# A change to a kernel

A Trainium2 kernel in Tile. Each change is traced through the code before it is run; then its result is given, and at the end why.

## The inputs

From the reference program:

~~~python
D_MODEL = 2048
BATCH = 1
SEQ = 256
DEPTH = 2
CHUNK = 64
Q_BLOCK = 128
CONV_DIM = D_MODEL
CONV_WIDTH = 31
N_HEADS = 16
QK_NOPE = 128
QK_ROPE = 64
QK_HEAD = QK_NOPE + QK_ROPE
V_HEAD = 128
MLA_DIM = N_HEADS * V_HEAD
Q_LORA = 512
KV_LORA = 512
ROPE_THETA = 10000.0
EPS = 1e-6
IN_SIZES = (CONV_DIM, CONV_DIM, CONV_DIM, Q_LORA, KV_LORA, QK_ROPE, MLA_DIM, D_MODEL, D_MODEL)
IN_DIM = 3 * CONV_DIM + Q_LORA + KV_LORA + QK_ROPE + MLA_DIM + 2 * D_MODEL
kernel_name = "hybrid_conformer_mla_gated_merge"
_drawn_inputs = setup_inputs
def setup_inputs(seed: int = 0) -> dict:
    key = jax.random.key(seed)
    ks = jax.random.split(key, 24)
    f32 = jnp.float32
    def nrm(k, shape, scale):
        return jax.random.normal(k, shape, f32) * scale
    def gain(k, shape):
        return 1.0 + 0.02 * jax.random.normal(k, shape, f32)
    x = jax.random.normal(ks[0], (BATCH, SEQ, D_MODEL), f32)
    offsets = jax.random.randint(ks[1], (BATCH, 1), 0, 1024, dtype=jnp.int32)
    positions = offsets + jnp.arange(SEQ, dtype=jnp.int32)[None, :]
    return {
        "x": x,
        "positions": positions,
        "norm_g": gain(ks[2], (DEPTH, D_MODEL)),
        "w_in": nrm(ks[3], (DEPTH, D_MODEL, IN_DIM), D_MODEL ** -0.5),
        "conv_w": nrm(ks[4], (DEPTH, CONV_WIDTH, CONV_DIM), CONV_WIDTH ** -0.5),
        "conv_b": nrm(ks[5], (DEPTH, CONV_DIM), 0.02),
        "conv_ln_g": gain(ks[6], (DEPTH, CONV_DIM)),
        "conv_ln_b": nrm(ks[7], (DEPTH, CONV_DIM), 0.02),
        "q_a_g": gain(ks[8], (DEPTH, Q_LORA)),
        "w_uq": nrm(ks[9], (DEPTH, Q_LORA, N_HEADS * QK_HEAD), Q_LORA ** -0.5),
        "kv_a_g": gain(ks[10], (DEPTH, KV_LORA)),
        "w_ukv": nrm(ks[11], (DEPTH, KV_LORA, N_HEADS * (QK_NOPE + V_HEAD)), KV_LORA ** -0.5),
        "q_norm_g": gain(ks[12], (DEPTH, QK_HEAD)),
        "k_norm_g": gain(ks[13], (DEPTH, QK_HEAD)),
        "w_proj_conv": nrm(ks[14], (DEPTH, CONV_DIM, D_MODEL), CONV_DIM ** -0.5),
        "w_proj_mla": nrm(ks[15], (DEPTH, MLA_DIM, D_MODEL), MLA_DIM ** -0.5),
        "w_out": nrm(ks[16], (DEPTH, D_MODEL, D_MODEL), D_MODEL ** -0.5),
    }
def setup_inputs(seed=0):
    import zlib
    import numpy as np
    out = dict(_drawn_inputs(seed))
    spreads = {}
    factors = {'norm_g': 6.338,
     'conv_b': 4.653,
     'conv_ln_g': 8.0,
     'conv_ln_b': 8.0,
     'q_a_g': 8.0,
     'kv_a_g': 8.0,
     'q_norm_g': 8.0,
     'k_norm_g': 8.0}
    for name, (base, spread) in spreads.items():
        noise = np.random.default_rng([zlib.crc32(name.encode()), seed]).standard_normal(out[name].shape)
        drawn = base * np.exp(spread * noise) if base else spread * noise
        out[name] = __import__('jax').numpy.asarray(drawn.astype(out[name].dtype))
    for name, factor in factors.items():
        out[name] = (out[name] * factor).astype(out[name].dtype)
    return out
~~~

## The kernel

This version passes the check below. Parts that the changes do not touch are left out, as marked.

~~~python
from collections import deque
from contextlib import ExitStack
import numpy as np
import concourse.bass as bass
import concourse.tile as tile
from concourse import mybir
from concourse._compat import with_exitstack
from concourse.masks import make_identity
F32 = mybir.dt.float32
F32R = mybir.dt.float32r
I32 = mybir.dt.int32
AF = mybir.ActivationFunctionType
ALU = mybir.AluOpType
AX = mybir.AxisListType
PSUM = bass.MemoryType.PSUM
P = 128
T = 2
SEQ = 256
D = 2048
NCT = D // P
DEPTH = 2
CONV_W = 31
PAD = CONV_W - 1
N_HEADS = 16
NOPE = 128
ROPE = 64
HALF = ROPE // 2
QK = NOPE + ROPE
# ... lines 29 to 36 stand in the diff
O_A, O_GLU, O_CGATE = 0, D, 2 * D
O_DOWN = 3 * D
O_MGATE = O_DOWN + DOWN
# ... lines 40 to 50 stand in the diff
    pi = Fraction(
        "3.14159265358979323846264338327950288419716939937510582097494459230781640628620899"
    )
    rest, out = 1 / (2 * pi), []
    for i in range(REVOLUTION_PIECES):
        unit = Fraction(1, 1 << (12 * (i + 1)))
        n = int(rest / unit)
        out.append(float(n * unit))
        rest -= n * unit
    return out
def blocks_of_layer():
    s = {"win": [], "wuq": [], "wukv": [], "wpc": [], "wpm": [], "wo": []}
    for _, n in DOWN_BLOCKS:
        s["win"].append(n)
    s["win"] += [512] * 24
    s["wuq"] = [2 * QK] * NPAIR
    s["wukv"] = [2 * (NOPE + VH)] * NPAIR
    for w in ("wpc", "wpm", "wo"):
# ... lines 69 to 75 stand in the diff
    layer_c = pool("layer_c", 1)
    raw_p = pool("raw", 3)
    split_p = pool("split", 3)
    big = pool("big", 6)
    uv_p = pool("uv", 9)
    work = pool("work", 1)
    work2 = pool("work2", 2)
    wide_p = pool("wide", 4)
    small = pool("small", 2)
    dram = pool("dram", 1, space=bass.MemoryType.DRAM)
    acc_p = pool("acc", 4, space=PSUM)
    tp_p = pool("tp", 2, space=PSUM)
    s_p = pool("s", 1, space=PSUM)
    x1_dram = dram.tile([T, P, D], F32, name="x1_dram")
    streams = {"win": (win, 16), "wuq": (wuq, 4), "wukv": (wukv, 4), "wpc": (wpc, 16), "wpm": (wpm, 16), "wo": (wo, 16)}
    taken = {}
    pieces, splits = [], []
    def plan(layer, stream):
        ap, nk = streams[stream]
        i, at = taken.get((layer, stream), (0, 0))
        n = blocks_of_layer()[stream][i]
        mine = []
        for g in range(nk // KG):
            size = P * KG * n
            pieces.append((ap[layer, at : at + size].rearrange("(p k c) -> p k c", p=P, k=KG), n))
            at += size
            for h in range(KG // KS):
                splits.append((len(pieces) - 1, h, n))
# ... lines 104 to 118 stand in the diff
            return
        piece, h, n = splits[i]
        load(piece)
        r = loaded[piece][:, h * KS : (h + 1) * KS, :]
        hi = split_p.tile([P, KS, n], F32R, tag="hi", name=f"hi{i}")
        lo = split_p.tile([P, KS, n], F32R, tag="lo", name=f"lo{i}")
        with tc.high_priority(offset=SPLIT_SOONER):
            nc.scalar.copy(hi, r)
            nc.vector.tensor_sub(lo, r, hi.bitcast(F32))
        done[i] = hi, lo
        for a in range(1, LOAD_AHEAD + 1):
            load(piece + a)
    attn, fill = deque(), deque()
    budget = {"fill": 0.0, "rate": 0.0}
    def background():
        if attn:
            attn.popleft()()
        budget["fill"] = min(budget["fill"] + budget["rate"], 4.0)
# ... lines 137 to 146 stand in the diff
            (f[1] if isinstance(f, tuple) else f)()
    def product(planned, stat, evacuate):
        nk, n, mine = planned
        pts = [acc_p.tile([P, 512], F32, tag="acc", name=f"acc{mine[0]}_{t}") for t in range(T)]
        for j, i in enumerate(mine):
            for a in range(SPLIT_AHEAD + 1):
                split(i + a)
            hi, lo = done[i]
            for t in range(T):
                for kk in range(KS):
                    k = j * KS + kk
                    sh, sl = stat(k, t)
                    first, last = k == 0, k == nk - 1
                    nc.tensor.matmul(pts[t][:, :n], sh, hi[:, kk, :], start=first, stop=False)
                    nc.tensor.matmul(pts[t][:, :n], sh, lo[:, kk, :], start=False, stop=False)
                    nc.tensor.matmul(pts[t][:, :n], sl, hi[:, kk, :], start=False, stop=last)
# ... lines 163 to 167 left out
    def stat_of(hi, lo):
        return lambda k, t: (hi[:, k, t * P : (t + 1) * P], lo[:, k, t * P : (t + 1) * P])
    def rsqrt(y, ms):
        shape = list(ms.shape)
        t = (wide_p if shape[-1] > 8 else work).tile(shape, F32, tag="w" if shape[-1] > 8 else f"rsq{shape[-1]}", name="rsq_t")
        yi, ti = y.bitcast(I32), t.bitcast(I32)
        nc.vector.tensor_scalar(ti, ms.bitcast(I32), 1, None, op0=ALU.logical_shift_right)
        nc.vector.tensor_scalar(yi, ti, -1.0, RSQRT_SEED, op0=ALU.mult, op1=ALU.add)
        for _ in range(3):
            nc.vector.tensor_mul(t, y, y)
            nc.vector.scalar_tensor_tensor(t, t, -0.5, ms, op0=ALU.mult, op1=ALU.mult)
            nc.vector.scalar_tensor_tensor(y, t, 1.5, y, op0=ALU.add, op1=ALU.mult)
    def rms_factor(out_ap, sums, n):
        ms = small.tile(list(sums.shape), F32, tag=f"ms{sums.shape[-1]}", name="ms")
        nc.vector.tensor_scalar(ms, sums, 1.0 / n, EPS, op0=ALU.mult, op1=ALU.add)
        rsqrt(out_ap, ms)
    ident = const.tile([P, P], F32, name="ident")
# ... lines 185 to 198 stand in the diff
        n = T * HALF
        invf_t = const.tile([P, HALF], F32, name="invf_t")
        nc.gpsimd.dma_start(invf_t, invf.partition_broadcast(P))
        pos_t = const.tile([P, T], I32, name="pos_t")
        nc.gpsimd.dma_start(pos_t, pos)
        posf = const.tile([P, T], F32, name="posf")
        nc.vector.tensor_copy(posf, pos_t)
        ang = const.tile([P, T, HALF], F32, name="ang")
        for t in range(T):
            nc.vector.tensor_scalar(ang[:, t, :], invf_t, posf[:, t : t + 1], None, op0=ALU.mult)
        ah = const.tile([P, T, HALF], F32R, name="ang_hi")
        nc.vector.tensor_copy(ah, ang)
        al = const.tile([P, T, HALF], F32, name="ang_lo")
        nc.vector.tensor_sub(al, ang, ah.bitcast(F32))
        turn = const.tile([P, T, HALF], F32, name="turn")
        whole = const.tile([P, T, HALF], F32, name="whole")
        frac = const.tile([P, T, HALF], F32, name="frac")
        big_half = 1.5 * 2.0**23
        def reduce_to(dst, src, scale):
            nc.vector.tensor_scalar(whole, src, scale, big_half, op0=ALU.mult, op1=ALU.add)
            nc.vector.tensor_scalar(whole, whole, -big_half, None, op0=ALU.add)
            nc.vector.scalar_tensor_tensor(dst, src, scale, whole, op0=ALU.mult, op1=ALU.subtract)
        first = True
        for piece in revolution_pieces():
            for a in (ah.bitcast(F32), al):
                reduce_to(turn if first else frac, a, piece)
                if not first:
                    nc.vector.tensor_add(turn, turn, frac)
                first = False
        for dst, shift in ((sin2, 0.0), (cos2, 0.25)):
            nc.vector.tensor_scalar(frac, turn, shift, None, op0=ALU.add)
            reduce_to(ang, frac, 1.0)
            for h in range(2):
                nc.scalar.activation(dst[:, :, h, :], ang, AF.Sin, scale=2.0 * np.pi)
    rinv_x = const.tile([P, T], F32, name="rinv_x")
    ss_x = const.tile([P, T, 4], F32, name="ss_x")
    def sum_x():
        tot = small.tile([P, T], F32, tag="totx", name="totx")
        nc.vector.reduce_sum(tot, ss_x, axis=AX.X)
# ... lines 238 to 247 stand in the diff
        )
    def first_sums():
# ... lines 250 to 256 stand in the diff
    for l in range(DEPTH):
# ... lines 258 to 282 stand in the diff
        def down_after(down=down, qkc=qkc, ss_d=ss_d, r_d=r_d, kpe=kpe, ccq=ccq, ssq_t=ssq_t, gqk=gqk, row=row, C=C):
            for t in range(T):
                for i, (a, n) in enumerate(((0, LORA), (LORA, LORA), (2 * LORA, ROPE))):
                    junk = work.tile([P, 512], F32, tag="junk", name="junk")
                    nc.scalar.activation(junk[:, :n], down[:, t, a : a + n], AF.Square, accum_out=ss_d[:, i, t : t + 1])
            rms_factor(r_d.rearrange("p a t -> p (a t)"), ss_d[:, 0:2, :].rearrange("p a t -> p (a t)"), LORA)
            for i in range(2):
                for t in range(T):
                    d = down[:, t, i * LORA : (i + 1) * LORA]
                    nc.vector.scalar_tensor_tensor(
                        d, d, r_d[:, i, t : t + 1], row[:, i * LORA : (i + 1) * LORA], op0=ALU.mult, op1=ALU.mult
                    )
            for c in range(0, 8, 2):
                tp = tp_p.tile([P, 2, SEQ], F32, tag="tp", name="tp_d")
                for j in range(2):
                    for t in range(T):
                        nc.tensor.transpose(
                            tp[:, j, t * P : (t + 1) * P], down[:, t, (c + j) * P : (c + j + 1) * P], ident
                        )
                nc.scalar.copy(qkc[:, 0, c : c + 2, :], tp)
                nc.vector.tensor_sub(qkc[:, 1, c : c + 2, :], tp, qkc[:, 0, c : c + 2, :].bitcast(F32))
            def gained(dst, table, base):
                g = row[:, base : base + ROPE].unsqueeze(1).broadcast_to([P, T, ROPE])
                nc.vector.tensor_mul(dst, table.rearrange("p t h d -> p t (h d)"), g)
            gained(ccq, cos2, R_KR)
            gained(ssq_t, sin2, R_KR)
            ka = work.tile([P, T, ROPE], F32, tag="qa", name="ka")
            kb = work.tile([P, T, ROPE], F32, tag="qb", name="kb")
            kp = down[:, :, 2 * LORA :]
            nc.vector.tensor_mul(ka, kp, ccq)
            nc.vector.tensor_mul(kb, kp, ssq_t)
            nc.vector.tensor_sub(kpe[:, :, :HALF], ka[:, :, :HALF], kb[:, :, HALF:])
# ... lines 315 to 329 stand in the diff
            [pv[:, 1536 + i * 512 : 2048 + i * 512].rearrange("p (t h d) -> p t h d", t=T, h=2) for i in (2 * j, 2 * j + 1)]
            for j in range(2)
        ]
        o_sb = big.tile([P, N_HEADS, SEQ], F32, tag="big", name=f"o_sb{l}")
        rinv = layer_c.tile([P, T, N_HEADS], F32, tag="rinv", name="rinv")
        pairs = {}
        def pair_of(b, pairs=pairs, v_split=v_split):
# ... lines 337 to 343 stand in the diff
                )
            return pairs[b]
        def uq_evac(b, t, ps, pair_of=pair_of):
            p = pair_of(b)
            nc.scalar.copy(p["q"][:, t].rearrange("p h d -> p (h d)"), ps)
            for h in range(2):
                junk = work.tile([P, 512], F32, tag="junk", name="junk")
                nc.scalar.activation(
                    junk[:, :QK], ps[:, h * QK : (h + 1) * QK], AF.Square, accum_out=p["ss"][:, 0, t, h : h + 1]
                )
        def ukv_evac(b, t, ps, pair_of=pair_of):
            p = pair_of(b)
# ... lines 356 to 366 stand in the diff
                ss, q, k = p["ss"], p["q"], p["k"]
                nc.vector.tensor_add(ss[:, 1], ss[:, 1], ss_d[:, 2, :].unsqueeze(2).broadcast_to([P, T, 2]))
                r = small.tile([P, 2, T, 2], F32, tag="r_p", name="r_p")
                flat = lambda a: a.rearrange("p a t h -> p (a t h)")
                rms_factor(flat(r), flat(ss), QK)
                rs = small.tile([P, T, 2], F32, tag="rs_p", name="rs_p")
# ... lines 373 to 422 stand in the diff
                nc.vector.tensor_mul(nb, nb, st["rs"])
                pr = work.tile([P, 2 * P + 2 * SEQ], F32, tag="pr", name="pr")
                sums = small.tile([P, T, 2], F32, tag="sums", name="sums")
                at = 0
                st["pr"] = []
                for t, s, nkeys in ((0, s0, P), (1, s1, SEQ)):
                    for h in range(2):
                        dst = pr[:, at : at + nkeys]
                        nc.scalar.activation(
                            dst, s[:, h, :], AF.Exp,
                            bias=nb[:, t, h : h + 1], scale=st["rs"][:, t, h : h + 1],
                            accum_out=sums[:, t, h : h + 1],
                        )
                        st["pr"].append(dst)
                        at += nkeys
                nc.vector.reciprocal(rinv[:, :, 2 * b : 2 * b + 2], sums)
            def turn_p():
                pr = st["pr"]
                tp0 = tp_p.tile([P, 2, SEQ], F32, tag="tp", name="tp_p0")
                tp1 = tp_p.tile([P, 2, P], F32, tag="tp", name="tp_p1")
                for h in range(2):
                    nc.tensor.transpose(tp0[:, h, :P], pr[h], ident)
                for h in range(2):
                    nc.tensor.transpose(tp0[:, h, P:], pr[2 + h][:, :P], ident)
                for h in range(2):
                    nc.tensor.transpose(tp1[:, h, :], pr[2 + h][:, P:], ident)
                for dst, src in ((slice(0, SEQ), tp0), (slice(SEQ, SEQ + P), tp1)):
                    nc.scalar.copy(pt_h[:, :, dst], src)
                    nc.vector.tensor_sub(pt_l[:, :, dst], src, pt_h[:, :, dst].bitcast(F32))
            def values():
                o_ps = tp_p.tile([P, 2, SEQ], F32, tag="tp", name="o_ps")
                pt, v = (pt_h, pt_l), (p["vh"], p["vl"])
                for h in range(2):
                    todo = [(0, 0, 0), (1, 0, 0), (1, 1, 0), (1, 0, 1), (0, 1, 0), (0, 0, 1)]
                    for n, (kt, i, j) in enumerate(todo):
                        queries = slice(0, SEQ) if kt == 0 else slice(SEQ, SEQ + P)
                        nc.tensor.matmul(
                            o_ps[:, h, kt * P :], v[j][:, kt, h, :], pt[i][:, h, queries],
                            start=n == 0, stop=n == len(todo) - 1,
                        )
# ... lines 463 to 471 stand in the diff
        glu_tp = {}
        def glu_evac(b, t, ps, us=us, glu_tp=glu_tp):
            r = rinv_x[:, t : t + 1]
            su = wide_p.tile([P, 2, 256], F32, tag="w", name="su")
            sg, u = su[:, 0], su[:, 1]
            nc.scalar.activation(sg, ps[:, 256:], AF.Sigmoid, scale=r)
            nc.vector.scalar_tensor_tensor(u, ps[:, :256], r, sg, op0=ALU.mult, op1=ALU.mult)
            if t == 0:
                glu_tp[b] = tp_p.tile([P, 2, SEQ], F32, tag="tp", name="tp_u")
            for j in range(2):
                nc.tensor.transpose(glu_tp[b][:, j, t * P : (t + 1) * P], u[:, j * P : (j + 1) * P], ident)
            if t == T - 1:
                ut = uv_p.tile([P, 2, PAD + SEQ], F32, tag="uv", name="u_t")
                nc.gpsimd.memset(ut[:, :, :PAD], 0.0)
                nc.scalar.copy(ut[:, :, PAD:], glu_tp.pop(b))
                us[b] = ut
        def conv(b, us=us, vs=vs, s1=s1, C=C):
            def tap(k):
                if k == 0:
                    vs[b] = uv_p.tile([P, 2, PAD + SEQ], F32, tag="uv", name="v_t")
                u, v = us[b], vs[b]
                for j in range(2):
                    ct = 2 * b + j
# ... lines 495 to 505 stand in the diff
                            nc.vector.tensor_copy(s1, v[:, j, :SEQ])
                        else:
                            nc.vector.tensor_add(s1, s1, v[:, j, :SEQ])
                    us.pop(b)
# ... lines 510 to 517 stand in the diff
                mu = tp_p.tile([P, SEQ], F32, tag="tp", name="mu")
                nc.tensor.matmul(mu, ones, s1, start=True, stop=True)
                nc.vector.tensor_copy(mu_sb, mu)
            def centre(b):
                v = vs[b][:, :, :SEQ]
                nc.vector.tensor_sub(v, v, wide(mu_sb))
                if b == 0:
                    nc.scalar.activation(s2, v, AF.Square)
                else:
                    sq = wide_p.tile([P, 2, SEQ], F32, tag="w", name="sq")
                    nc.scalar.activation(sq, v, AF.Square)
                    nc.vector.tensor_add(s2, s2, sq)
            def var():
                ps = tp_p.tile([P, SEQ], F32, tag="tp", name="var")
                for j in range(2):
                    nc.tensor.matmul(ps, ones, s2[:, j, :], start=j == 0, stop=j == 1)
                nc.vector.tensor_scalar(ms, ps, EPS, None, op0=ALU.add)
                rsqrt(rstd, ms)
            def apply(b):
                v = vs[b][:, :, :SEQ]
                nc.vector.tensor_mul(v, v, wide(rstd))
                for j in range(2):
                    ct = 2 * b + j
                    nc.scalar.activation(
                        v[:, j, :], v[:, j, :], AF.Silu,
                        bias=C[:, C_LB + ct : C_LB + ct + 1], scale=C[:, C_LG + ct : C_LG + ct + 1],
                    )
            fill.append((0.8, mean))
            for b in range(8):
                fill.append((1.2, lambda b=b: centre(b)))
            fill.append((4.5, var))
            for b in range(8):
                fill.append((0.7, lambda b=b: apply(b)))
        keep = {}
        def four(evac_src, dst_hi, dst_lo, c, t):
            tp = tp_p.tile([P, 4, P], F32, tag="tp", name="tp4")
            for j in range(4):
                nc.tensor.transpose(tp[:, j, :], evac_src[:, j * P : (j + 1) * P], ident)
            sl = (slice(None), slice(4 * c, 4 * c + 4), slice(t * P, (t + 1) * P))
            nc.scalar.copy(dst_hi[sl], tp)
            nc.vector.tensor_sub(dst_lo[sl], tp, dst_hi[sl].bitcast(F32))
        def mgate_evac(c, t, ps, keep=keep, o_sb=o_sb, rinv=rinv):
            if c == 0 and t == 0:
                keep["o"] = [big.tile([P, NCT, SEQ], F32R, tag="big", name=f"oT{i}") for i in range(2)]
            g = wide_p.tile([P, 4, P], F32, tag="w", name="gate")
            heads = slice(4 * c, 4 * c + 4)
            nc.scalar.activation(g, ps.rearrange("p (h d) -> p h d", h=4), AF.Silu, scale=rinv_x[:, t : t + 1])
            nc.vector.tensor_mul(g, g, rinv[:, t, heads].unsqueeze(2).broadcast_to([P, 4, P]))
            tp = tp_p.tile([P, 4, P], F32, tag="tp", name="tp_mg")
            for j in range(4):
                nc.tensor.transpose(tp[:, j, :], g[:, j, :], ident)
            z = o_sb[:, heads, t * P : (t + 1) * P]
            nc.vector.tensor_mul(z, tp, z)
            if t == T - 1:
                hi, lo = (a[:, heads, :] for a in keep["o"])
                nc.scalar.copy(hi, o_sb[:, heads, :])
                nc.vector.tensor_sub(lo, o_sb[:, heads, :], hi.bitcast(F32))
        def gmla_evac(c, t, ps, keep=keep):
            if c == 0 and t == 0:
                keep["ym"] = big.tile([P, T, D], F32, tag="big", name="ym")
            nc.scalar.activation(keep["ym"][:, t, c * 512 : (c + 1) * 512], ps, AF.Sigmoid, scale=rinv_x[:, t : t + 1])
# ... lines 579 to 581 left out
        def gconv_evac(c, t, ps, keep=keep):
            if c == 0 and t == 0:
                keep["sc"] = big.tile([P, T, D], F32, tag="big", name="sc")
            nc.scalar.activation(keep["sc"][:, t, c * 512 : (c + 1) * 512], ps, AF.Sigmoid, scale=rinv_x[:, t : t + 1])
        def cgate_evac(c, t, ps, keep=keep, vs=vs):
            if c == 0 and t == 0:
                keep["yc"] = [big.tile([P, NCT, SEQ], F32R, tag="big", name=f"ycT{i}") for i in range(2)]
            g = wide_p.tile([P, 512], F32, tag="w", name="gate")
            nc.scalar.activation(g, ps, AF.Silu, scale=rinv_x[:, t : t + 1])
            tp = tp_p.tile([P, 4, P], F32, tag="tp", name="tp_cg")
            for j in range(4):
                nc.tensor.transpose(tp[:, j, :], g[:, j * P : (j + 1) * P], ident)
            for i in range(2):
                v = vs[2 * c + i][:, :, t * P : (t + 1) * P]
                nc.vector.tensor_mul(v, tp[:, 2 * i : 2 * i + 2, :], v)
            if t == T - 1:
                hi, lo = keep["yc"]
                for b in (2 * c, 2 * c + 1):
                    v = vs[b][:, :, :SEQ]
                    nc.scalar.copy(hi[:, 2 * b : 2 * b + 2, :], v)
                    nc.vector.tensor_sub(lo[:, 2 * b : 2 * b + 2, :], v, hi[:, 2 * b : 2 * b + 2, :].bitcast(F32))
        def pconv_evac(c, t, ps, keep=keep):
            if c == 0 and t == 0:
                keep["y"] = [big.tile([P, NCT, SEQ], F32R, tag="big", name=f"yT{i}") for i in range(2)]
            blk = slice(c * 512, (c + 1) * 512)
            g = wide_p.tile([P, 512], F32, tag="w", name="gate")
# ... lines 608 to 610 left out
        def wout_evac(c, t, ps, keep=keep, l=l, last_layer=last_layer):
            blk = slice(c * 512, (c + 1) * 512)
            xt = wide_p.tile([P, 512], F32, tag="w", name="xres")
            nc.gpsimd.dma_start(xt, (x if l == 0 else x1_dram)[t, :, blk])
            nc.vector.tensor_add(xt, ps, xt)
            if last_layer:
                nc.sync.dma_start(out[t, :, blk], xt)
                return
            nc.gpsimd.dma_start(x1_dram[t, :, blk], xt)
            if c == 0 and t == 0:
                keep["h"] = [big.tile([P, NCT, SEQ], F32R, tag="big", name=f"hT{i}") for i in range(2)]
            junk = work.tile([P, 512], F32, tag="junk", name="junk")
            nc.scalar.activation(junk, xt, AF.Square, accum_out=ss_x[:, t, c : c + 1])
            tp = tp_p.tile([P, 4, P], F32, tag="tp", name="tp_h")
            for j in range(4):
                nc.tensor.transpose(tp[:, j, :], xt[:, j * P : (j + 1) * P], ident)
# ... lines 627 to 633 stand in the diff
                    lo[:, ct, t * P : (t + 1) * P], tp[:, j, :], g, a.bitcast(F32), op0=ALU.mult, op1=ALU.subtract
                )
        for kind, i, pl in planned:
            if kind == "down":
                if l == 0 and i == 0:
                    first_sums()
                elif i == 0:
                    sum_x()
                product(pl, stat_of(h_hi, h_lo), lambda t, ps, i=i: down_evac(i, t, ps))
                if l == 0 and i == 0:
                    rope_tables()
                if i == len(DOWN_BLOCKS) - 1:
                    down_after()
            elif kind == "glu":
# ... lines 648 to 650 left out
            elif kind == "uq":
                product(pl, lambda k, t: (qkc[:, 0, k, t * P : (t + 1) * P], qkc[:, 1, k, t * P : (t + 1) * P]),
                        lambda t, ps, i=i: uq_evac(i, t, ps))
            elif kind == "ukv":
                product(pl, lambda k, t: (qkc[:, 0, 4 + k, t * P : (t + 1) * P], qkc[:, 1, 4 + k, t * P : (t + 1) * P]),
                        lambda t, ps, i=i: ukv_evac(i, t, ps))
                attention(i)
                if i == NPAIR - 1:
                    layernorm()
            elif kind == "mgate":
                budget["rate"] = 1.2
                if i == 3:
                    drain(attn)
                product(pl, stat_of(h_hi, h_lo), lambda t, ps, i=i: mgate_evac(i, t, ps))
            elif kind == "gmla":
                product(pl, stat_of(h_hi, h_lo), lambda t, ps, i=i: gmla_evac(i, t, ps))
            elif kind == "pmla":
                product(pl, stat_of(*keep["o"]), lambda t, ps, i=i: pmla_evac(i, t, ps))
            elif kind == "gconv":
                product(pl, stat_of(h_hi, h_lo), lambda t, ps, i=i: gconv_evac(i, t, ps))
            elif kind == "cgate":
# ... lines 672 to 674 left out
            elif kind == "pconv":
# ... lines 676 to 680 left out
def _blocked(w, widths):
    k, at, out = w.shape[0] // (KG * P), 0, []
    for n in widths:
        b = w[:, at : at + n].reshape(k, KG, P, n).transpose(0, 2, 1, 3)
        out.append(b.reshape(-1))
        at += n
    return np.concatenate(out)
def _columns():
    cols = [np.arange(O_DOWN, O_DOWN + DOWN)]
    for b in range(8):
        cols += [np.arange(O_A + 256 * b, O_A + 256 * (b + 1)), np.arange(O_GLU + 256 * b, O_GLU + 256 * (b + 1))]
    for o in (O_MGATE, O_GMLA, O_GCONV, O_CGATE):
        cols.append(np.arange(o, o + D))
    return np.concatenate(cols)
def _layout(inp):
    f = lambda n: np.asarray(inp[n])
    bl = blocks_of_layer()
    cols = _columns()
    x = f("x").reshape(SEQ, D)
    pc = lambda v: v.reshape(NCT, P).T
# ... lines 701 to 725 stand in the diff
        "wukv": both("w_ukv", "wukv"),
        "wpc": both("w_proj_conv", "wpc"),
        "wpm": both("w_proj_mla", "wpm"),
# ... lines 729 to 735 stand in the diff
    import concourse.bacc as _bacc
    from concourse.bass_utils import run_bass_kernel_spmd as _run
    nc = _bacc.Bacc("TRN2", target_bir_lowering=False, num_devices=1)
    arrays, args = {}, []
    for name, a in _layout(inputs).items():
        a = np.ascontiguousarray(a)
        arrays[f"in_{name}"] = a
        args.append(nc.dram_tensor(f"in_{name}", a.shape, mybir.dt.from_np(a.dtype), kind="ExternalInput").ap())
    args.append(nc.dram_tensor("out_0", (T, P, D), F32, kind="ExternalOutput").ap())
    with tile.TileContext(nc, schedule_with_timeline_sim=True) as tc:
        trunk(tc, *args)
    r = _run(nc, [arrays], core_ids=[0])
    return r.results[0]["out_0"].reshape(1, SEQ, D)
~~~

## The check

Each version is built for the chip and then run in the instruction-level simulator with its race detector on. The run must end, and the outputs must be finite and agree with the reference within bounds. A version can fail by a data race, a semaphore race, a deadlock, NaN or inf, wrong values, a read of memory that it has not written, or a refusal by the build. The simulator fills memory that was never written with NaN and refuses most reads of bytes that still belong to an earlier tile. Tile gives a tile its slot at its first write; tiles of one tag take their slots in the order in which the code first writes them, while other ready work may be reordered; a deadlock over slots is found when the kernel is built.

## Change 1, to the kernel above

~~~diff
--- before.py
+++ after.py
@@ -29,8 +29,8 @@
 VH = 128
 LORA = 512
 DOWN = 2 * LORA + ROPE
-HALF_QK = QK // 2
 NPAIR = N_HEADS // 2
+CHUNK = 64
 EPS = 1e-6
 MASKED = -3.0e38
 RSQRT_SEED = float(0x5F3759DF)
@@ -40,11 +40,12 @@
 O_GCONV = O_MGATE + D
 O_GMLA = O_GCONV + D
 DOWN_BLOCKS = ((0, 384), (384, 384), (768, 320))
-C_G, C_CB, C_LG, C_LB, C_QG, C_KG, C_CW = 0, 16, 32, 48, 64, 66, 68
+C_CB, C_LG, C_LB, C_QG, C_KG, C_CW = 0, 16, 32, 48, 49, 50
 C_N = C_CW + NCT * CONV_W
 R_QA, R_KVA, R_QR, R_KR, R_N = 0, LORA, 2 * LORA, 2 * LORA + ROPE, 2 * LORA + 2 * ROPE
 KG = 4
 KS = 2
+N_WARM = 30
 REVOLUTION_PIECES = 6
 def revolution_pieces():
     from fractions import Fraction
@@ -69,7 +70,7 @@
         s[w] = [512] * 4
     return s
 @with_exitstack
-def trunk(ctx: ExitStack, tc: tile.TileContext, xT, x, pos, win, wuq, wukv, wpc, wpm, wo, cst, rows, masks, invf, out):
+def trunk(ctx: ExitStack, tc: tile.TileContext, xT, x, g_in, pos, win, wuq, wukv, wpc, wpm, wo, cst, rows, invf, out):
     nc = tc.nc
     pool = lambda name, bufs, **kw: ctx.enter_context(tc.tile_pool(name=name, bufs=bufs, **kw))
     const = pool("const", 1)
@@ -104,15 +105,29 @@
                 mine.append(len(splits) - 1)
         taken[layer, stream] = (i + 1, at)
         return nk, n, mine
+    plans = []
+    for l in range(DEPTH):
+        order = [("down", i, "win") for i in range(len(DOWN_BLOCKS))] + [("glu", 0, "win")]
+        for b in range(NPAIR):
+            order += [("uq", b, "wuq"), ("ukv", b, "wukv")]
+            if b + 1 < 8:
+                order.append(("glu", b + 1, "win"))
+        for kind, s in (("mgate", "win"), ("gmla", "win"), ("pmla", "wpm"), ("gconv", "win"), ("cgate", "win"), ("pconv", "wpc"), ("wout", "wo")):
+            order += [(kind, i, s) for i in range(4)]
+        plans.append([(k, i, plan(l, s)) for k, i, s in order])
     loaded, done = {}, {}
     LOAD_AHEAD, SPLIT_AHEAD = 2, 2
-    SPLIT_SOONER, FILL_LATER = 100, 500
+    SPLIT_SOONER = 100
     def load(i):
         if i >= len(pieces) or i in loaded:
             return
         ap, n = pieces[i]
         t = raw_p.tile([P, KG, n], F32, tag="raw", name=f"raw{i}")
-        nc.sync.dma_start(t, ap)
+        step = KS if i == 0 else KG
+        for k in range(0, KG, step):
+            if i == 0:
+                load_x(k // step)
+            nc.sync.dma_start(t[:, k : k + step, :], ap[:, k : k + step, :])
         loaded[i] = t
     def split(i):
         if i >= len(splits) or i in done:
@@ -137,10 +152,7 @@
         while fill and budget["fill"] > 0:
             cost, f = fill.popleft()
             budget["fill"] -= cost
-            before = tc.cur_priority
-            tc.cur_priority = before + FILL_LATER
             f()
-            tc.cur_priority = before
     def drain(q):
         while q:
             f = q.popleft()
@@ -185,14 +197,18 @@
     make_identity(nc, ident)
     ones = const.tile([P, P], F32, name="ones")
     nc.vector.memset(ones, 1.0 / D)
-    consts = []
-    for l in range(DEPTH):
-        c = const.tile([P, C_N], F32, name=f"cst{l}")
-        nc.gpsimd.dma_start(c, cst[l])
-        consts.append(c)
+    ones_r = const.tile([P, P], F32R, name="ones_r")
+    nc.scalar.copy(ones_r, ones)
+    warm = tp_p.tile([P, P], F32, tag="tp", name="warm")
+    for i in range(N_WARM):
+        nc.tensor.matmul(warm, ones_r, ones_r, start=i == 0, stop=i == N_WARM - 1)
+    gains = const.tile([P, DEPTH, NCT], F32, name="gains")
+    nc.sync.dma_start(gains, g_in)
     x_in = big.tile([P, NCT, SEQ], F32, tag="big", name="x_in")
-    for g in range(4):
-        nc.scalar.dma_start(x_in[:, 4 * g : 4 * g + 4, :], xT[:, 4 * g : 4 * g + 4, :])
+    x_chunks = [(0, 2), (2, 4), (4, 8), (8, 12), (12, 16)]
+    def load_x(i):
+        a, b = x_chunks[i]
+        nc.sync.dma_start(x_in[:, a:b, :], xT[:, a:b, :])
     cos2 = const.tile([P, T, 2, HALF], F32, name="cos2")
     sin2 = const.tile([P, T, 2, HALF], F32, name="sin2")
     def rope_tables():
@@ -238,10 +254,17 @@
         rms_factor(rinv_x, tot, D)
     h_hi = big.tile([P, NCT, SEQ], F32R, tag="big", name="h_hi")
     h_lo = big.tile([P, NCT, SEQ], F32R, tag="big", name="h_lo")
-    for a in range(3):
-        load(a)
+    load(0)
+    for i in range(2, len(x_chunks)):
+        load_x(i)
+        if i < len(x_chunks) - 1:
+            load(i - 1)
+    consts = []
+    for l in range(DEPTH):
+        c = const.tile([P, C_N], F32, name=f"cst{l}")
+        consts.append(c)
     for c in range(NCT):
-        g = consts[0][:, C_G + c : C_G + c + 1]
+        g = gains[:, 0, c : c + 1]
         nc.scalar.activation(h_hi[:, c, :], x_in[:, c, :], AF.Copy, scale=g)
         nc.vector.scalar_tensor_tensor(
             h_lo[:, c, :], x_in[:, c, :], g, h_hi[:, c, :].bitcast(F32), op0=ALU.mult, op1=ALU.subtract
@@ -250,7 +273,7 @@
         for t in range(T):
             for c in range(4):
                 xt = wide_p.tile([P, 512], F32, tag="w", name="xres")
-                nc.gpsimd.dma_start(xt, x[t, :, c * 512 : (c + 1) * 512])
+                nc.sync.dma_start(xt, x[t, :, c * 512 : (c + 1) * 512])
                 junk = work.tile([P, 512], F32, tag="junk", name="junk")
                 nc.scalar.activation(junk, xt, AF.Square, accum_out=ss_x[:, t, c : c + 1])
         sum_x()
@@ -258,25 +281,19 @@
         last_layer = l == DEPTH - 1
         C = consts[l]
         col = lambda base, i=0, C=C: C[:, base + i : base + i + 1]
-        order = [("down", i, "win") for i in range(len(DOWN_BLOCKS))] + [("glu", 0, "win")]
-        for b in range(NPAIR):
-            order += [("uq", b, "wuq"), ("ukv", b, "wukv")]
-            if b + 1 < 8:
-                order.append(("glu", b + 1, "win"))
-        for kind, s in (("mgate", "win"), ("gmla", "win"), ("pmla", "wpm"), ("gconv", "win"), ("cgate", "win"), ("pconv", "wpc"), ("wout", "wo")):
-            order += [(kind, i, s) for i in range(4)]
-        planned = [(k, i, plan(l, s)) for k, i, s in order]
+        planned = plans[l]
         down_row = big.tile([P, T * DOWN + R_N], F32, tag="big", name=f"down{l}")
         down = down_row[:, : T * DOWN].rearrange("p (t n) -> p t n", t=T)
         row = down_row[:, T * DOWN :]
-        nc.gpsimd.dma_start(row, rows[l].partition_broadcast(P))
+        nc.sync.dma_start(row, rows[l].partition_broadcast(P))
+        nc.sync.dma_start(C, cst[l])
         qkc = big.tile([P, 2, 8, SEQ], F32R, tag="big", name=f"qkc{l}")
         ss_d = small.tile([P, 3, T], F32, tag="ss_d", name="ss_d")
         r_d = small.tile([P, 2, T], F32, tag="r_d", name="r_d")
         kpe = layer_c.tile([P, T, ROPE], F32, tag="kpe", name="kpe")
         ccq = layer_c.tile([P, T, ROPE], F32, tag="ccq", name="ccq")
         ssq_t = layer_c.tile([P, T, ROPE], F32, tag="ssq_t", name="ssq_t")
-        gqk = layer_c.tile([P, 2], F32, tag="gqk", name="gqk")
+        gqk = layer_c.tile([P, 1], F32, tag="gqk", name="gqk")
         def down_evac(i, t, ps, down=down):
             at, n = DOWN_BLOCKS[i]
             nc.scalar.activation(down[:, t, at : at + n], ps, AF.Copy, scale=rinv_x[:, t : t + 1])
@@ -315,15 +332,12 @@
             nc.vector.tensor_add(kpe[:, :, HALF:], kb[:, :, :HALF], ka[:, :, HALF:])
             gained(ccq, cos2, R_QR)
             gained(ssq_t, sin2, R_QR)
-            nc.vector.tensor_mul(gqk, C[:, C_QG : C_QG + 2], C[:, C_KG : C_KG + 2])
-        qk_t = big.tile([P, 4, 2, 2, SEQ], F32R, tag="big", name=f"qk_t{l}")
-        msk = wide_p.tile([P, 2, SEQ], F32, tag="w", name="msk")
-        nc.gpsimd.dma_start(msk[HALF_QK : HALF_QK + 2], masks)
-        for i in (0, 2):
-            for h in range(2):
-                nc.gpsimd.tensor_copy(
-                    qk_t[HALF_QK : HALF_QK + 2, i, 1, h, :], msk[HALF_QK : HALF_QK + 2, i // 2, :]
-                )
+            nc.vector.tensor_mul(gqk, C[:, C_QG : C_QG + 1], C[:, C_KG : C_KG + 1])
+        qk_t = big.tile([P, 14 * SEQ], F32R, tag="big", name=f"qk_t{l}")
+        nope_t = qk_t[:, : 8 * SEQ].rearrange("p (i h s) -> p i h s", i=4, h=2)
+        rope_t = qk_t[:, 8 * SEQ : 12 * SEQ].rearrange("p (i h s) -> p i h s", i=2, h=2)
+        rope_l = qk_t[:, 12 * SEQ :].rearrange("p (h s) -> p h s", h=2)
+        nc.gpsimd.memset(rope_l.bitcast(F32), 0.0)
         pv = big.tile([P, 3584], F32R, tag="big", name=f"pv{l}")
         pt_h, pt_l = (pv[:, i * 768 : (i + 1) * 768].rearrange("p (h q) -> p h q", h=2) for i in range(2))
         v_split = [
@@ -337,7 +351,8 @@
             if b not in pairs:
                 pairs[b] = dict(
                     q=work2.tile([P, T, 2, QK], F32, tag="q", name="q"),
-                    k=work2.tile([P, T, 2, QK], F32, tag="k", name="k"),
+                    k=work2.tile([P, T, 2, NOPE], F32, tag="k", name="k"),
+                    r=work2.tile([P, 2, T, 2, ROPE], F32, tag="r", name="r"),
                     vh=v_split[b % 2][0],
                     vl=v_split[b % 2][1],
                     ss=small.tile([P, 2, T, 2], F32, tag="ss_p", name="ss_p"),
@@ -356,11 +371,11 @@
             v = ps.rearrange("p (h a d) -> p h a d", h=2, a=2)
             nc.scalar.copy(p["vh"][:, t], v[:, :, 1, :])
             nc.vector.tensor_sub(p["vl"][:, t], v[:, :, 1, :], p["vh"][:, t].bitcast(F32))
-            nc.scalar.copy(p["k"][:, t, :, :NOPE], v[:, :, 0, :])
+            nc.scalar.copy(p["k"][:, t], v[:, :, 0, :])
             for h in range(2):
                 junk = work.tile([P, 512], F32, tag="junk", name="junk")
                 nc.scalar.activation(junk[:, :NOPE], v[:, h, 0, :], AF.Square, accum_out=p["ss"][:, 1, t, h : h + 1])
-        def attention(b, pair_of=pair_of, ss_d=ss_d, kpe=kpe, ccq=ccq, ssq_t=ssq_t, gqk=gqk, qk_t=qk_t, o_sb=o_sb, pt_h=pt_h, pt_l=pt_l, rinv=rinv):
+        def attention(b, pair_of=pair_of, ss_d=ss_d, kpe=kpe, ccq=ccq, ssq_t=ssq_t, gqk=gqk, nope_t=nope_t, rope_t=rope_t, rope_l=rope_l, o_sb=o_sb, pt_h=pt_h, pt_l=pt_l, rinv=rinv):
             p = pair_of(b)
             st = {}
             def stats():
@@ -373,50 +388,61 @@
                 nc.vector.tensor_scalar(rs, r[:, 0], float(QK**-0.5), None, op0=ALU.mult)
                 st["rs"] = rs
                 rk = r[:, 1].unsqueeze(3)
-                nc.vector.tensor_mul(k[:, :, :, :NOPE], k[:, :, :, :NOPE], rk.broadcast_to([P, T, 2, NOPE]))
+                nc.vector.tensor_mul(k, k, rk.broadcast_to([P, T, 2, NOPE]))
                 nc.vector.tensor_mul(
-                    k[:, :, :, NOPE:], kpe.unsqueeze(2).broadcast_to([P, T, 2, ROPE]), rk.broadcast_to([P, T, 2, ROPE])
+                    p["r"][:, 1], kpe.unsqueeze(2).broadcast_to([P, T, 2, ROPE]), rk.broadcast_to([P, T, 2, ROPE])
                 )
                 qr = q[:, :, :, NOPE:]
                 qa = work.tile([P, T, 2, ROPE], F32, tag="qa", name="qa")
                 qb = work.tile([P, T, 2, ROPE], F32, tag="qb", name="qb")
                 nc.vector.tensor_mul(qa, qr, ccq.unsqueeze(2).broadcast_to([P, T, 2, ROPE]))
                 nc.vector.tensor_mul(qb, qr, ssq_t.unsqueeze(2).broadcast_to([P, T, 2, ROPE]))
+                qr = p["r"][:, 0]
                 nc.vector.tensor_sub(qr[:, :, :, :HALF], qa[:, :, :, :HALF], qb[:, :, :, HALF:])
                 nc.vector.tensor_add(qr[:, :, :, HALF:], qb[:, :, :, :HALF], qa[:, :, :, HALF:])
-            def turn(which, part):
+            halves = (slice(0, ROPE), slice(ROPE, 2 * ROPE))
+            def turn_nope(which):
                 src = p["qk"[which]]
-                lo_d, hi_d = part * HALF_QK, (part + 1) * HALF_QK
                 tp = tp_p.tile([P, 2, SEQ], F32, tag="tp", name="tp_qk")
                 for h in range(2):
                     for t in range(T):
-                        nc.tensor.transpose(tp[:HALF_QK, h, t * P : (t + 1) * P], src[:, t, h, lo_d:hi_d], ident)
-                hi, lo = qk_t[:HALF_QK, 2 * which, part], qk_t[:HALF_QK, 2 * which + 1, part]
-                s = tp[:HALF_QK]
+                        nc.tensor.transpose(tp[:, h, t * P : (t + 1) * P], src[:, t, h, :NOPE], ident)
+                hi, lo = nope_t[:, 2 * which], nope_t[:, 2 * which + 1]
                 if which == 0:
-                    g = gqk[:HALF_QK, part : part + 1]
-                    nc.scalar.activation(hi, s, AF.Copy, scale=g)
-                    nc.vector.scalar_tensor_tensor(lo, s, g, hi.bitcast(F32), op0=ALU.mult, op1=ALU.subtract)
+                    nc.scalar.activation(hi, tp, AF.Copy, scale=gqk)
+                    nc.vector.scalar_tensor_tensor(lo, tp, gqk, hi.bitcast(F32), op0=ALU.mult, op1=ALU.subtract)
                 else:
-                    nc.scalar.copy(hi, s)
-                    nc.vector.tensor_sub(lo, s, hi.bitcast(F32))
+                    nc.scalar.copy(hi, tp)
+                    nc.vector.tensor_sub(lo, tp, hi.bitcast(F32))
+            def turn_rope(which):
+                src = p["r"][:, which]
+                tp = tp_p.tile([P, SEQ], F32, tag="tp", name="tp_rope")
+                for t in range(T):
+                    nc.tensor.transpose(tp[:, t * P : (t + 1) * P], src[:, t].rearrange("p h d -> p (h d)"), ident)
+                for h in range(2):
+                    own, other = halves[h], halves[1 - h]
+                    nc.scalar.copy(rope_t[own, which, h, :], tp[own])
+                    if which == 0:
+                        nc.vector.tensor_sub(rope_t[other, 0, h, :], tp[own], rope_t[own, 0, h, :].bitcast(F32))
+                    else:
+                        nc.scalar.copy(rope_t[other, 1, h, :], tp[own])
+                        nc.vector.tensor_sub(rope_l[own, h, :], tp[own], rope_t[own, 1, h, :].bitcast(F32))
             def scores():
                 s0 = s_p.tile([P, 2, P], F32, tag="s0", name="s0")
                 s1 = s_p.tile([P, 2, SEQ], F32, tag="s1", name="s1")
                 for t, s, nkeys in ((0, s0, P), (1, s1, SEQ)):
+                    qs, ks = slice(t * P, (t + 1) * P), slice(0, nkeys)
                     for h in range(2):
-                        n = 0
-                        for part in range(2):
-                            for qi, ki in ((0, 2), (1, 2), (0, 3)):
-                                rows_n = HALF_QK + (2 if part == 1 and (qi, ki) == (0, 2) else 0)
-                                nc.tensor.matmul(
-                                    s[:, h, :],
-                                    qk_t[:rows_n, qi, part, h, t * P : (t + 1) * P],
-                                    qk_t[:rows_n, ki, part, h, :nkeys],
-                                    start=n == 0,
-                                    stop=n == 5,
-                                )
-                                n += 1
+                        terms = [
+                            (rope_t[:, 0, h, qs], rope_t[:, 1, h, ks]),
+                            (nope_t[:, 0, h, qs], nope_t[:, 2, h, ks]),
+                            (nope_t[:, 0, h, qs], nope_t[:, 3, h, ks]),
+                            (nope_t[:, 1, h, qs], nope_t[:, 2, h, ks]),
+                            (rope_t[:, 0, h, qs], rope_l[:, h, ks]),
+                        ]
+                        for n, (qa, ka) in enumerate(terms):
+                            nc.tensor.matmul(s[:, h, :], qa, ka, start=n == 0, stop=n == len(terms) - 1)
+                    nc.vector.memset(s[:CHUNK, :, nkeys - CHUNK :], MASKED)
                 nb = small.tile([P, T, 2], F32, tag="nb", name="nb")
                 nc.vector.tensor_reduce(nb[:, 0], s0, axis=AX.X, op=ALU.max, negate=True)
                 nc.vector.tensor_reduce(nb[:, 1], s1, axis=AX.X, op=ALU.max, negate=True)
@@ -463,9 +489,9 @@
                 nc.scalar.copy(o_sb[:, 2 * b : 2 * b + 2, :], o_ps)
                 pairs.pop(b)
             attn.append(stats)
-            for which in range(2):
-                for part in range(2):
-                    attn.append(lambda which=which, part=part: turn(which, part))
+            for turn in (turn_rope, turn_nope):
+                for which in range(2):
+                    attn.append(lambda turn=turn, which=which: turn(which))
             attn.extend((scores, turn_p, values))
         us, vs = {}, {}
         s1 = layer_c.tile([P, SEQ], F32, tag="s1c", name="s1c")
@@ -495,11 +521,12 @@
                     w = C[:, C_CW + ct * CONV_W + k : C_CW + ct * CONV_W + k + 1]
                     dst, src = v[:, j, :SEQ], u[:, j, k : k + SEQ]
                     if k == 0:
-                        nc.vector.tensor_scalar(
+                        i = nc.vector.tensor_scalar(
                             dst, src, w, C[:, C_CB + ct : C_CB + ct + 1], op0=ALU.mult, op1=ALU.add
                         )
                     else:
-                        nc.vector.scalar_tensor_tensor(dst, src, w, dst, op0=ALU.mult, op1=ALU.add)
+                        i = nc.vector.scalar_tensor_tensor(dst, src, w, dst, op0=ALU.mult, op1=ALU.add)
+                    tc.keep_in_program_order(i)
                 if k == CONV_W - 1:
                     for j in range(2):
                         if b == 0 and j == 0:
@@ -510,8 +537,8 @@
             for k in range(CONV_W):
                 fill.append((0.7, lambda k=k: tap(k)))
         def layernorm(vs=vs, s1=s1, C=C):
-            s2 = work2.tile([P, 2, SEQ], F32, tag="q", name="s2")
-            stats = work2.tile([P, 3, SEQ], F32, tag="k", name="ln_stats")
+            s2 = work2.tile([P, 2, SEQ], F32, tag="k", name="s2")
+            stats = work2.tile([P, 3, SEQ], F32, tag="q", name="ln_stats")
             mu_sb, ms, rstd = (stats[:, i] for i in range(3))
             wide = lambda a: a.unsqueeze(1).broadcast_to([P, 2, SEQ])
             def mean():
@@ -627,7 +654,7 @@
             hi, lo = keep["h"]
             for j in range(4):
                 ct = 4 * c + j
-                g = consts[l + 1][:, C_G + ct : C_G + ct + 1]
+                g = gains[:, l + 1, ct : ct + 1]
                 a = hi[:, ct, t * P : (t + 1) * P]
                 nc.scalar.activation(a, tp[:, j, :], AF.Copy, scale=g)
                 nc.vector.scalar_tensor_tensor(
@@ -701,25 +728,18 @@
     cst = np.zeros((DEPTH, P, C_N), np.float32)
     rows = np.zeros((DEPTH, R_N), np.float32)
     for l in range(DEPTH):
-        for at, n in ((C_G, "norm_g"), (C_CB, "conv_b"), (C_LG, "conv_ln_g"), (C_LB, "conv_ln_b")):
+        for at, n in ((C_CB, "conv_b"), (C_LG, "conv_ln_g"), (C_LB, "conv_ln_b")):
             cst[l, :, at : at + NCT] = pc(f(n)[l])
         for at, n in ((C_QG, "q_norm_g"), (C_KG, "k_norm_g")):
-            g = f(n)[l]
-            cst[l, :HALF_QK, at] = g[:HALF_QK]
-            cst[l, :HALF_QK, at + 1] = 1.0
-            cst[l, : NOPE - HALF_QK, at + 1] = g[HALF_QK:NOPE]
+            cst[l, :, at] = f(n)[l, :NOPE]
         cst[l, :, C_CW:] = f("conv_w")[l].reshape(CONV_W, NCT, P).transpose(2, 1, 0).reshape(P, -1)
         rows[l] = np.concatenate([f("q_a_g")[l], f("kv_a_g")[l], f("q_norm_g")[l, NOPE:], f("k_norm_g")[l, NOPE:]])
-    masks = np.zeros((2, 2, SEQ), np.float32)
-    masks[0, 0, :64] = 1.0
-    masks[0, 1, 64:128] = MASKED
-    masks[1, 0, 128:192] = 1.0
-    masks[1, 1, 192:] = MASKED
     invf = (10000.0 ** (-(np.arange(0, ROPE, 2).astype(np.float64) / ROPE))).astype(np.float32)
     both = lambda n, s: np.stack([_blocked(f(n)[l], bl[s]) for l in range(DEPTH)])
     return {
         "xT": np.ascontiguousarray(x.reshape(SEQ, NCT, P).transpose(2, 1, 0)),
         "x": x.reshape(T, P, D),
+        "g": np.ascontiguousarray(f("norm_g").reshape(DEPTH, NCT, P).transpose(2, 0, 1)),
         "pos": np.ascontiguousarray(f("positions").reshape(T, P).T),
         "win": np.stack([_blocked(f("w_in")[l][:, cols], bl["win"]) for l in range(DEPTH)]),
         "wuq": both("w_uq", "wuq"),
@@ -729,7 +749,6 @@
         "wo": both("w_out", "wo"),
         "cst": cst,
         "rows": rows,
-        "masks": masks,
         "invf": invf,
     }
 def kernel(**inputs):
~~~

### Trace

1. Hunks in order.
 - Constants: `HALF_QK` and `C_G` go, `CHUNK` and `N_WARM` arrive, `C_*` offsets are renumbered. The signature gains `g_in` and loses `masks`.
 - All plans are made before any load. Piece 0 loads in two halves, each preceded by a `load_x`.
 - `FILL_LATER` goes. New: `ones_r`, `warm` (tag tp), `gains`, chunked x loads on sync. The `cst`, `rows` and first-sum DMAs move to sync.
 - `gqk` is [P,1]. `qk_t` is [P,3584] with views `nope_t`, `rope_t`, `rope_l`; `rope_l` gets a memset.
 - `k` shrinks, tag `r` is new. The turns, scores and mask are rewritten.
 - Conv taps call `tc.keep_in_program_order`. The layernorm tags q and k swap. Host layout changes.

2. Host arguments. `_layout` yields xT, x, g, pos, win, wuq, wukv, wpc, wpm, wo, cst, rows, invf, then out. The signature has that order. `g` is (2,16,128) transposed by (2,0,1), giving (128,2,16), the shape of `gains`. Columns: CB 0-15, LG 16-31, LB 32-47, QG 48, KG 49, CW from 50. `gqk` multiplies columns 48 and 49, the first 128 gains of q and k. The rope gains still come through `ccq`/`ssq_t` and `kpe`. Consistent.

3. Is x written before it is read? `load(0)` has step 2: k=0 calls `load_x(0)` (0:2), k=2 calls `load_x(1)` (2:4). Then i=2 gives 4:8 and `load(1)`, i=3 gives 8:12 and `load(2)`, i=4 gives 12:16. All 16 chunks precede the `h_hi` loop. `load_x` and `x_in` are bound before the first `load`. `gains` has its DMA before the loop too.

4. Slots across layers. Splits now run ahead over the layer boundary. `split(i+2)` reuses the slot of split i-1, whose matmuls are already in the code. A raw load of piece p+2 reuses the slot of p-1, both of whose halves were split. With three slots each this is the same recurrence as inside a layer, so no cycle.

5. Sync queue. The layer 1 `row` DMA needs a big slot. Live at that point are two hT, two yT, down1 and qk_t1: six, against `bufs=6`. Work that frees older slots is traced earlier and needs only loads issued earlier. The first-sum DMAs wait on four `w` slots freed by ScalarE squares, which need no later load. `C` of layer 1 is written at that layer's start; the only earlier consumer of layer-1 constants, the gain in `wout_evac`, now reads `gains[:, l + 1, ...]`. No unwritten read.

6. `warm`: 30 matmuls on [128,128], start only on the first, in a tp slot. Nobody reads it; the slot goes on to a later tp tile. `ones_r` is written by `nc.scalar.copy`. Banks remain acc 4, tp 2, s0 1, s1 1: eight.

7. Rope packing. `src[:, t]` is [128, 2, 64], flattened to 128 columns, so its transpose puts head 0 on partitions 0-63 and head 1 on 64-127. For h=0, q: rows 0-63 hold q_hi, rows 64-127 hold q_lo. For k: both halves hold k_hi. Term one gives q_hi·k_hi + q_lo·k_hi. `rope_l` has k_lo on own and zero on other, so the last term gives q_hi·k_lo. h=1 is the mirror. Are the zeros kept? Writes to `rope_l` name only `own` for each h, so the memset half survives every pair.

8. Operands. `tensor_sub(rope_t[other, ...], tp[own], rope_t[own, ...])` has one PSUM input, one SBUF input, both starting at the same partition; the output starts 64 away, at 0 or 64. The Trainium skill's VectorE page models a changed output start quadrant as a held start, not as illegal, and the PSUM page's limit of one tensor input is kept. The GpSimd memset is in SBUF. Does the F32 bitcast memset upset an F32R matmul? The bytes are zero, exact in either form; the skill does not say that a build check looks at the writer's dtype. This stays a small open risk.

9. Nope part. `nope_t` indices 0..3 are q_hi, q_lo, k_hi, k_lo; the three products pair (0,2), (0,3), (1,2). `src[:, t, h, :NOPE]` suits k of [P,T,2,128]. The assignment of `p["qk"]` does not appear in printed lines; the unchanged read had the same key, so no verdict rests on it.

10. Mask. t=0: rows 0-63, columns 64:128. t=1: rows 0-63 (queries 128-191), columns 192:256. These match the removed masks. The write is 4-byte F32 to PSUM, after the matmuls and before the reduce on the same tile, so Tile orders it. Each head's group ends before the next starts in that bank, so cleared written-bits cost nothing. -3e38 times an `rs` below 1 stays finite, and exp gives 0.

11. Pair 0 rope q: `qa`, `qb` read `q[..., NOPE:]`, and the result goes to `p["r"][:, 0]`; k goes to index 1. Both halves of q rope are written before `turn_rope(0)`. `turn=turn` binds the loop variable.

12. Layernorm tags. `s2` is 512 floats in k (512); `ln_stats` is 768 in q (768). An attention block still queues eight steps.

13. Space, bytes per partition padded to 32: const 8896, layer_c 2720, raw 24576, split 24576, big 98304, uv 20736, work 7264, work2 6144+4096+4096=14336, wide 8192, small 704. Sum 210304 against about 212,800. It fits by about 2,500 on the visible tiles.

14. `keep_in_program_order(i)` receives the VectorE instruction; taps already form an in-place chain per v half, so program order contradicts no dependency among the taps of one half. Whether that call adds anything else is not shown. Removing `FILL_LATER` alters only priority.

15. Weighing. No step reached a fault. The riskiest new access is the full 128-row read of `rope_l` in the last score term, closed by `nc.gpsimd.memset(rope_l.bitcast(F32), 0.0)` and the `own`-only writes. What remains is a build check on that memset's dtype or on the narrow space margin. The forecast is a pass.

Verdict before the run: it passes the check (chance of passing: 80 in 100).

### Result

The version passed the check.

## Why change 1 passed

A near version failed with a data race:

~~~text
PsumBankConflict: PSUM bank conflict (core 0): PE WRITE(s0_1266) and the earlier PE WRITE(s0_1266) both use PSUM bank 6, partitions 0-31, and nothing orders them: the earlier instruction is PE instruction #604 and engine PE is only synchronized with PE instructions through #585. PSUM collision: two Tensor Engine matmuls from different row tiles (stationary operands at SBUF partitions 0 and 64, tiling mode 64x128) write the same PSUM bank quadrant (partitions 0-127 and 0-127) without ordering. The PE array runs different row tiles of one tiling mode concurrently; on trn2 this is NRT error 1004 (PSUM_COLLISION) at 4 or more fp32 columns per matmul and silently wrong sums at 1-2 columns.
[cut]
~~~

From that version to this one:

~~~diff
--- before.py
+++ after.py
@@ -334,8 +334,9 @@
             gained(ssq_t, sin2, R_QR)
             nc.vector.tensor_mul(gqk, C[:, C_QG : C_QG + 1], C[:, C_KG : C_KG + 1])
-        qk_t = big.tile([P, 13 * SEQ], F32R, tag="big", name=f"qk_t{l}")
+        qk_t = big.tile([P, 14 * SEQ], F32R, tag="big", name=f"qk_t{l}")
         nope_t = qk_t[:, : 8 * SEQ].rearrange("p (i h s) -> p i h s", i=4, h=2)
         rope_t = qk_t[:, 8 * SEQ : 12 * SEQ].rearrange("p (i h s) -> p i h s", i=2, h=2)
-        rope_l = qk_t[:, 12 * SEQ :]
+        rope_l = qk_t[:, 12 * SEQ :].rearrange("p (h s) -> p h s", h=2)
+        nc.gpsimd.memset(rope_l.bitcast(F32), 0.0)
         pv = big.tile([P, 3584], F32R, tag="big", name=f"pv{l}")
         pt_h, pt_l = (pv[:, i * 768 : (i + 1) * 768].rearrange("p (h q) -> p h q", h=2) for i in range(2))
@@ -426,5 +427,5 @@
                     else:
                         nc.scalar.copy(rope_t[other, 1, h, :], tp[own])
-                        nc.vector.tensor_sub(rope_l[own], tp[own], rope_t[own, 1, h, :].bitcast(F32))
+                        nc.vector.tensor_sub(rope_l[own, h, :], tp[own], rope_t[own, 1, h, :].bitcast(F32))
             def scores():
                 s0 = s_p.tile([P, 2, P], F32, tag="s0", name="s0")
@@ -433,5 +434,4 @@
                     qs, ks = slice(t * P, (t + 1) * P), slice(0, nkeys)
                     for h in range(2):
-                        own = halves[h]
                         terms = [
                             (rope_t[:, 0, h, qs], rope_t[:, 1, h, ks]),
@@ -439,5 +439,5 @@
                             (nope_t[:, 0, h, qs], nope_t[:, 3, h, ks]),
                             (nope_t[:, 1, h, qs], nope_t[:, 2, h, ks]),
-                            (rope_t[own, 0, h, qs], rope_l[own, ks]),
+                            (rope_t[:, 0, h, qs], rope_l[:, h, ks]),
                         ]
                         for n, (qa, ka) in enumerate(terms):
~~~

The easiest place to break is the last score term, q_hi·k_lo for the rope part. Each head has only 64 rope rows, so a natural form slices partitions: the near version used `(rope_t[own, 0, h, qs], rope_l[own, ks])`. That puts the stationary operand at partition 0 for head 0 and 64 for head 1, two row tiles of mode 64x128, both writing the one bank of `s0`. The message reports exactly those start partitions, `s0_1266` and PSUM bank 6; the pair is likely head 0's and head 1's last terms. The deciding rule, in the message and on the PSUM page: two TensorE writes from different row tiles of one tiling mode into one bank and quadrant need ordering beyond the queue; and Tile, by the Tile page, gives two TensorE instructions queue order only.

This version uses `(rope_t[:, 0, h, qs], rope_l[:, h, ks])`. All 128 rows take part, so there is no second row tile. The other half of `rope_t[:, 0, h]` holds q_lo and must meet zeros. Hence a plane per head (`14 * SEQ` instead of `13 * SEQ`), `nc.gpsimd.memset(rope_l.bitcast(F32), 0.0)`, and low-part writes limited to `rope_l[own, h, :]`. The zeros therefore survive every pair of the layer. How the near version behaves on a chip is not run.

The trace in hindsight. The forecast was right, but the trace never raised row tiles. Steps 7 and 15 pick the right access and prove its arithmetic: q_lo meets zeros. They do not say that the full 128-row operand also avoids the PSUM conflict. Step 5 is false in "Live at that point are two hT, two yT, down1 and qk_t1: six": at the `row` DMA `qk_t1` has no write yet, so the count is five; its memset makes six. The space sum of step 13 recounts to 210304, margin about 2,500. The pass settles the doubts on the F32 memset (step 8), the margin (13) and `keep_in_program_order` (14), for the build and simulator only. Step 9 left open the assignment of `p["qk"]`, which no printed line shows; step 10's "`rs` below 1" was assumed, not derived.

To carry over. When a change makes matmuls contract over partition slices starting at 0 and 64, check whether they write the same PSUM bank; a full-height operand with zeroed spare rows avoids the second row tile, provided that nothing overwrites the zeros.
